# A change to a kernel

A Trainium2 kernel in raw Bass. Each change is traced through the code before it is run; then its result is given, and at the end why.

## The inputs

From the reference program:

~~~python
D_MODEL = 1024
BATCH = 1
SEQ = 512
DEPTH = 2
N_MIXERS = 2
N_POOL_LAYERS = (DEPTH + N_MIXERS - 1) // N_MIXERS
N_MLA_LAYERS = DEPTH // N_MIXERS
EXPAND = 2
POOL_WIDTH = EXPAND * D_MODEL
POOL_WINDOWS = (2, 4, 8, 16)
N_POOL_GROUPS = len(POOL_WINDOWS)
POOL_GROUP = POOL_WIDTH // N_POOL_GROUPS
N_HEADS = 16
QK_NOPE_DIM = 128
QK_ROPE_DIM = 64
QK_HEAD_DIM = QK_NOPE_DIM + QK_ROPE_DIM
V_HEAD_DIM = 128
Q_LORA_RANK = 384
KV_LORA_RANK = 256
MLA_WIDTH = N_HEADS * V_HEAD_DIM
MLA_IN_WIDTH = Q_LORA_RANK + KV_LORA_RANK + QK_ROPE_DIM + MLA_WIDTH
ROPE_THETA = 10000.0
Q_BLOCK = 128
EPS = 1e-6
DEPTH_2 = 1
CHUNK = 64
SGU_CHUNK = 128
HEAD_DIM = 64
D_ATTN = D_MODEL // 2
N_ATTN_HEADS = D_ATTN // HEAD_DIM
D_SGU = D_MODEL // 2
SGU_GROUP_DIM = 64
N_SGU_GROUPS = D_SGU // SGU_GROUP_DIM
D_MIX = D_ATTN + D_SGU
D_IN = 3 * D_ATTN + N_ATTN_HEADS + 2 * D_SGU
D_FF = -(-8 * D_MODEL // (3 * 256)) * 256
_drawn_inputs = setup_inputs
def setup_inputs(seed=0):
    out = dict(first_inputs(seed))
    for name, value in second_inputs(seed + 1).items():
        if name != "x":
            out[name + "_2"] = value
    return out
def setup_inputs(seed=0):
    import zlib
    import numpy as np
    out = dict(_drawn_inputs(seed))
    spreads = {}
    factors = {'pool_norm': 3.101,
     'pool_scale': 4.881,
     'mla_norm': 8.0,
     'mla_q_norm': 8.0,
     'mla_kv_norm': 8.0,
     'sgu_ln_g_2': 5.489,
     'sgu_ln_b_2': 32.084}
    for name, (base, spread) in spreads.items():
        noise = np.random.default_rng([zlib.crc32(name.encode()), seed]).standard_normal(out[name].shape)
        drawn = base * np.exp(spread * noise) if base else spread * noise
        out[name] = __import__('jax').numpy.asarray(drawn.astype(out[name].dtype))
    for name, factor in factors.items():
        out[name] = (out[name] * factor).astype(out[name].dtype)
    return out
~~~

## The kernel

This version passes the check below. Parts that the changes do not touch are left out, as marked.

~~~python
from contextlib import ExitStack
import numpy as np
import concourse.bass as bass
from concourse import mybir
P = 128
S = 512
NB = S // P
D = 1024
DC = D // P
POOL_W = 2048
WINDOWS = (2, 4, 8, 16)
PAD = max(WINDOWS)
PC = POOL_W // P
PG = PC // len(WINDOWS)
HEADS, NOPE, ROPE, VD = 16, 128, 64, 128
HALF = ROPE // 2
QC, KC = 384 // P, 256 // P
LC = QC + KC
MLA_SCALE = float(NOPE + ROPE) ** -0.5
GH = P // HALF
GROUPS = HEADS // GH
FOX_HEADS, FOX_D = 8, 64
FOX_PAIRS = FOX_HEADS // 2
D_ATTN = FOX_HEADS * FOX_D
SGU_G, SGU_D = 8, 64
D_SGU = SGU_G * SGU_D
AC = D_ATTN // P
SC = D_SGU // P
SGU_HALF = 64
FF = 2816
FC = FF // P
EPS = 1e-6
MASKED = -1e30
ROW = [P * b * (b + 1) // 2 for b in range(NB + 1)]
COLUMN = [sum(S - P * c for c in range(b)) for b in range(NB + 1)]
SCORE_BANK = (0, 0, 1, 2)
SCORE_AT = (0, P, 0, 0)
TWO_PI = 6.283185307179586
TWO_PI_PARTS = (6.28125, 0.0019340515136718750, 1.2556659146e-06)
ROUNDER = 12582912.0
COLUMN_SIZES = (("pool_norm", DC), ("pool_scale", PC), ("mla_norm", DC), ("q_norm", QC), ("kv_norm", KC),
                ("final_norm", DC), ("mix_norm", DC), ("out_norm", DC), ("ffn_norm", DC),
                ("final_norm_2", DC), ("b_s", SGU_G), ("inv_freq", 1), ("rope_sign", 1))
COLUMNS = {name: sum(n for _, n in COLUMN_SIZES[:i]) for i, (name, _) in enumerate(COLUMN_SIZES)}
N_COLUMNS = sum(n for _, n in COLUMN_SIZES)
TILE_SIZES = (("pool_u", PC), ("pool_z", PC), ("pool_group", PC * PG // 8), ("pool_out", PC), ("mla_in", LC + 2 + PC),
              ("heads", 5 * GROUPS), ("mla_out", PC), ("mix_qk", 8), ("mix_v", 4), ("mix_z", 8),
              ("mix_out", DC), ("ffn_up", 2 * FC), ("ffn_down", FC))
TILE = {name: sum(n for _, n in TILE_SIZES[:i]) for i, (name, _) in enumerate(TILE_SIZES)}
N_TILES = sum(n for _, n in TILE_SIZES)
RING = 4
RAW = 2
AHEAD = RING - 1
def sweep(engine, n, tail=0):
    turns = (n - tail) // RING
    for j in range(min(RING, n)):
        yield 0, j
    done = min(RING, n)
    if turns > 2:
        with engine.Fori(1, turns) as turn:
            for j in range(RING):
                yield turn, j
        done = turns * RING
    for unit in range(done, n):
        yield 0, unit
def starts(turn, j, n):
    return isinstance(turn, int) and j < n
class NormSemaphores:
    def __init__(self, sem, stage):
        self.x_ready = sem(f"{stage}_x_ready") if stage != "pool" else None
        self.xg_hi = sem(f"{stage}_xg_hi") if stage != "final" else None
        self.xg_lo = sem(f"{stage}_xg_lo") if stage != "final" else None
        self.squared = sem(f"{stage}_squared")
        self.summed = sem(f"{stage}_summed")
        self.mean = sem(f"{stage}_mean")
        self.prepared = sem(f"{stage}_prepared")
        self.inv = sem(f"{stage}_inv")
class HeadSemaphores:
    def __init__(self, sem, kind):
        self.scores = sem(f"{kind}_scores")
        self.peaks = sem(f"{kind}_peaks")
        self.exped = sem(f"{kind}_exped")
        self.transposed = sem(f"{kind}_transposed")
        self.prob_t_hi = sem(f"{kind}_prob_t_hi")
        self.prob_t_lo = sem(f"{kind}_prob_t_lo")
        self.weighted = sem(f"{kind}_weighted")
        self.out = sem(f"{kind}_out")
def build(nc, x_in, stream, columns, counts_in, positions, rows_in, w_s, w_f, spill, out):
    f32, f32r, i32 = mybir.dt.float32, mybir.dt.float32r, mybir.dt.int32
    ACT = mybir.ActivationFunctionType
    ALU = mybir.AluOpType
    X = mybir.AxisListType.X
    ctx = ExitStack()
    with ctx:
        def sem(name):
            return ctx.enter_context(nc.semaphore(name))
        def sb(name, shape, dtype=f32):
            return ctx.enter_context(nc.sbuf_tensor(name, shape, dtype))
        def place(kib, name, shape, dtype=f32):
            with ExitStack() as s:
                if kib:
                    s.enter_context(nc.sbuf_tensor(f"below_{name}", [P, int(kib * 256)], f32))
                return s.enter_context(nc.sbuf_tensor(name, shape, dtype))
        def plain(ap):
            return ap.bitcast(f32)
        raw = sb("raw", [P, RAW, 1024])
# ... lines 107 to 158 left out
        rope_q = place(108, "rope_q", [P, 2, GH, S], f32r)
# ... lines 160 to 163 left out
        turned_hi, turned_lo = (place(145 + 4 * i, f"turned_hl_{i}", [P, 2, S], f32r) for i in range(2))
# ... lines 165 to 189 left out
        bank = [ctx.enter_context(nc.psum_tensor(f"bank{b}", [P, S], f32)) for b in range(8)]
        MEAN_BANK = 7
        def col(name, k=0):
            at = COLUMNS[name] + k
            return cols[:, at:at + 1]
# ... lines 195 to 208 left out
        Y_BEFORE = {"pool_out": 0, "mla_out": PC}
        bank_done = {n: sem(f"{n}_bank_done") for n in ("pool_out", "mla_out", "mix_out", "ffn_down")}
        pos_in, angle_ready, table_done = sem("pos_in"), sem("angle_ready"), sem("table_done")
        mla_evac, lat_squared, lat_summed = sem("mla_evac"), sem("lat_squared"), sem("lat_summed")
# ... lines 213 to 217 left out
        unit_done, unit_hi, unit_evac = sem("unit_done"), sem("unit_hi"), sem("unit_evac")
        turned, turned_hi_done, turned_lo_done, rope_q_in = sem("turned"), sem("turned_hi_done"), sem("turned_lo_done"), sem("rope_q_in")
        mla, fox = HeadSemaphores(sem, "mla_head"), HeadSemaphores(sem, "fox_head")
        probs = sem("mla_head_probs")
# ... lines 222 to 235 left out
        UNITS = []
        for g in range(GROUPS):
            for j in range(GH):
                UNITS += [("k", g, j), ("q", g, j)]
                if j < 2:
                    UNITS += [("rope", g, j)]
            UNITS += [("v", g, b) for b in range(NB)]
        UNIT = {u: i for i, u in enumerate(UNITS)}
        def ends_tile(u):
            kind, g, j = u
            return kind == "rope" or (kind == "q" and j >= 2) or (kind == "v" and j == NB - 1)
        def unit_tile(u):
            kind, g, j = u
            return TILE["heads"] + 5 * g + (GH if kind == "v" else j)
        def wait_unit(engine, u):
            if ends_tile(u):
                engine.wait_ge(tile_used, unit_tile(u) + 1)
            else:
                engine.wait_ge(unit_done, sum(not ends_tile(o) for o in UNITS[:UNIT[u] + 1]))
        def hi_units(u):
            return sum(o[0] != "rope" for o in UNITS[:UNIT[u] + 1])
        block = ctx.enter_context(nc.Block())
        @block.sync
        def _(sp):
            for i in range(4):
                sp.dma_start(x[:, 2 * i:2 * i + 2, :], x_in[:, 2 * i:2 * i + 2, :]).then_inc(x_loaded[i], 16)
                if i == 0:
                    sp.dma_start(raw[:, 0, :], stream[0]).then_inc(tile_loaded[0], 16)
                if i == 3:
                    sp.dma_start(raw[:, 1, :], stream[1]).then_inc(tile_loaded[1], 16)
            for turn, j in sweep(sp, N_TILES):
                if not starts(turn, j, RAW):
                    sp.wait_ge(tile_lo, turn * RING + (j - RAW + 1))
                    sp.dma_start(raw[:, j % RAW, :], stream[turn * RING + j]).then_inc(tile_loaded[j % RAW], 16)
        @block.gpsimd
        def _(pool):
            pool.memset(ident[:], 0.0).then_inc(patterns, 1)
            pool.memset(mask[:], 0.0).then_inc(patterns, 1)
            pool.memset(upper[:], 1.0).then_inc(patterns, 1)
            pool.wait_ge(patterns, 3)
            pool.affine_select(out=ident[:], in_=ident[:], compare_op=ALU.not_equal, fill=1.0, base=0,
                               pattern=[[-1, P]], channel_multiplier=1).then_inc(patterns, 1)
            pool.affine_select(out=mask[:], in_=mask[:], compare_op=ALU.is_ge, fill=MASKED, base=0,
                               pattern=[[-1, P]], channel_multiplier=1).then_inc(patterns, 1)
            pool.affine_select(out=upper[:], in_=upper[:], compare_op=ALU.is_ge, fill=0.0, base=0,
                               pattern=[[1, P]], channel_multiplier=-1).then_inc(patterns, 1)
            for turn, j in sweep(pool, N_TILES):
                pool.wait_ge(tile_hi, turn * RING + (j + 1))
                pool.tensor_tensor(w_lo[:, j % RING, :], raw[:, j % RAW, :], plain(w_hi[:, j % RING, :]),
                                   ALU.subtract).then_inc(tile_lo, 1)
        @block.scalar
        def _(act):
            own = [0]
            def settle(instruction):
                own[0] += 1
                instruction.then_inc(asteps, 1)
                act.wait_ge(asteps, own[0])
            def split_tile(stage, turn, j):
                t = TILE[stage] + j + AHEAD
                if isinstance(turn, int) and t >= N_TILES:
                    return
                act.wait_ge(tile_loaded[t % RAW], turn * (16 * RING // RAW) + 16 * (t // RAW + 1))
                if not starts(turn, t, RING):
                    act.wait_ge(tile_used, turn * RING + (t - RING + 1))
                act.activation(w_hi[:, t % RING, :], raw[:, t % RAW, :], ACT.Copy).then_inc(tile_hi, 1)
            def norm_in(n, xg, sq, sqsum, gain, loaded=None):
                for k in range(DC):
                    if loaded:
                        act.wait_ge(loaded[k // 2], 16)
                    else:
                        act.wait_ge(n.x_ready, k + 1)
                    act.activation(xg[:, k, :], x[:, k, :], ACT.Copy, scale=gain(k)).then_inc(n.xg_hi, 1)
                    if k >= 3:
                        act.wait_ge(n.summed, k - 2)
                    act.activation(sq[:, k % 2, :] if k else sqsum[:], x[:, k, :], ACT.Square).then_inc(n.squared, 1)
            def norm_root(n):
                act.wait_ge(n.prepared, 1)
                act.activation(inv[:], mean_sq[:], ACT.Sqrt).then_inc(n.inv, 1)
# ... lines 314 to 317 left out
            act.wait_ge(cols_in, 16)
            split_tile("pool_u", 0, -3)
            norm_in(norm["pool"], pool_xg_hi, pool_sq, pool_sqsum, lambda k: col("pool_norm", k), x_loaded)
            split_tile("pool_u", 0, -2)
            split_tile("pool_u", 0, -1)
            for n in range(PC):
                split_tile("pool_u", 0, n)
                if n == 0:
                    norm_root(norm["pool"])
# ... lines 327 to 329 left out
            for n in range(PC):
                split_tile("pool_z", 0, n)
                if n == 0:
                    act.wait_ge(pooled_ready, PC)
# ... lines 334 to 339 left out
            for n in range(PC * PG // 8):
                split_tile("pool_group", 0, n)
            def out_split(stage, ready, before):
                def chunk_hi(turn, k):
                    act.wait_ge(ready, turn * RING + (k + 1))
                    if not starts(turn, k, RING):
                        act.wait_ge(tile_used, turn * RING + (TILE[stage] + k - RING + 1))
                    index = turn * RING + k
                    act.activation(y_hi[:, k % RING, :], z[:, index, :], ACT.Copy).then_inc(y_hi_done, 1)
                before()
                for k in range(AHEAD):
                    chunk_hi(0, k)
                for turn, j in sweep(act, PC, tail=AHEAD):
                    split_tile(stage, turn, j)
                    if not isinstance(turn, int) or j + AHEAD < PC:
                        chunk_hi(turn, j + AHEAD)
                    if stage == "pool_out" and isinstance(turn, int) and j == 3:
                        for i, table in enumerate((sin, cos)):
                            act.wait_ge(angle_ready, i + 1)
                            act.activation(table[:], reduced[:], ACT.Sin).then_inc(table_done, 1)
            def before_pool_out():
                act.wait_ge(tile_used, TILE["pool_out"])
                act.dma_start(pos_i[:], positions).then_inc(pos_in, 16)
            out_split("pool_out", y_ready, before_pool_out)
            norm_in(norm["mla"], mla_xg_hi, mla_sq, mla_sqsum, lambda k: col("mla_norm", k))
            act.dma_start(spill, x[:]).then_inc(x_spilled, 16)
            for u in range(LC + 2 + PC):
                split_tile("mla_in", 0, u)
                if u == 0:
                    norm_root(norm["mla"])
                if 1 <= u <= LC:
                    act.wait_ge(mla_evac, u)
                    act.activation(lat_sq[:, u - 1, :], lat[:, u - 1, :], ACT.Square).then_inc(lat_squared, 1)
                if u == LC + 2:
                    for i in range(2):
                        act.wait_ge(lat_prepared, i + 1)
                        act.activation(lat_sqsum[:, i, :], lat_sqsum[:, i, :], ACT.Sqrt).then_inc(lat_inv, 1)
                    act.wait_ge(rope_k_ready, 1)
                    act.activation(rope_k_hi[:], rope_a[:], ACT.Copy).then_inc(rope_k_hi_done, 1)
                if u == LC + 4:
                    for i in range(LC):
                        act.wait_ge(lat_ready, i + 1)
                        act.activation(lat_hi[:, i, :], lat[:, i, :], ACT.Copy).then_inc(lat_hi_done, 1)
                if u > LC + 2:
                    n = u - LC - 3
                    act.wait_ge(mla_evac, LC + 2 + n + 1)
                    act.activation(z[:, n, :], z[:, n, :], ACT.Silu).then_inc(mz_silu, 1)
            act.wait_ge(mla_evac, LC + 2 + PC)
            act.activation(z[:, PC - 1, :], z[:, PC - 1, :], ACT.Silu).then_inc(mz_silu, 1)
            def unit_high(u):
                kind, g, j = u
                if kind == "v":
                    if u == ("v", 0, 0):
                        act.wait_ge(x_spilled, 16)
                    target = v_hi
                else:
                    target = k_hi if kind == "k" else q_hi
                wait_unit(act, u)
                act.activation(target[:, j, :], bank[6 + UNIT[u] % 2][:], ACT.Copy).then_inc(unit_hi, 1)
            def prepare(g, j):
                split_tile("heads", 0, 5 * g + j)
                unit_high(("k", g, j))
                unit_high(("q", g, j))
            def turn_split(g):
                act.wait_ge(turned, 2 * g + 2)
                if g:
                    act.wait_ge(rope_q_in, 256 * g)
                for i, t in enumerate((turned_1, turned_2)):
                    act.activation(turned_hi[:, i, :], t[:], ACT.Copy).then_inc(turned_hi_done, 1)
            def rope_rows(g):
                act.wait_ge(turned_lo_done, 2 * g + 2)
                for part, source in enumerate((turned_hi, turned_lo)):
                    for i in range(2):
                        at = HALF * (2 * part + i)
                        for h in range(GH):
                            act.dma_start(plain(rope_q[at:at + HALF, g % 2, h, :]),
                                          plain(source[HALF * h:HALF * h + HALF, i, :])).then_inc(rope_q_in, 16)
            def values_high(g):
                split_tile("heads", 0, 5 * g + GH)
                for b in range(NB):
                    unit_high(("v", g, b))
            def exps(s, h, target, scale):
                for b in range(NB):
                    act.wait_ge(s.peaks, 3 * h + SCORE_BANK[b] + 1)
                    if b == 0 and h:
                        act.wait_ge(s.transposed, NB * h)
                    n = P * (b + 1)
                    act.activation(target[:, ROW[b]:ROW[b + 1]], bank[SCORE_BANK[b]][:, SCORE_AT[b]:SCORE_AT[b] + n],
                                   ACT.Exp, bias=neg_peak[:, h % 2, b:b + 1], scale=scale,
                                   accum_out=row_sum[:, h % 2, b:b + 1]).then_inc(s.exped, 1)
            def transposed_high(s, h, target):
                if h:
                    act.wait_ge(s.weighted, h)
                for b in range(NB):
                    act.wait_ge(s.transposed, NB * h + b + 1)
                    act.activation(target[:, COLUMN[b]:COLUMN[b + 1]], bank[3 + b % 2][:, 0:S - P * b],
                                   ACT.Copy).then_inc(s.prob_t_hi, 1)
            for j in range(GH):
                prepare(0, j)
                if j == 2:
                    turn_split(0)
            rope_rows(0)
            values_high(0)
            exps(mla, 0, prob, MLA_SCALE)
            for h in range(HEADS):
                g, j = h // GH + 1, h % GH
                if g < GROUPS and j == 2:
                    rope_rows(g)
                transposed_high(mla, h, prob_t_hi)
                if h + 1 < HEADS:
                    exps(mla, h + 1, prob, MLA_SCALE)
                if g < GROUPS:
                    prepare(g, j)
                    if j == 1:
                        turn_split(g)
                    if j == GH - 1:
                        values_high(g)
            def before_mla_out():
                act.wait_ge(mla.weighted, HEADS)
                act.dma_start(x[:], spill).then_inc(x_back, 16)
            out_split("mla_out", mla.out, before_mla_out)
            n = norm["mix"]
            act.dma_start(ln_g[:], rows_in[:, FOX_HEADS:FOX_HEADS + D_SGU]).then_inc(ln_in, 16)
            act.dma_start(ln_b[:], rows_in[:, FOX_HEADS + D_SGU:]).then_inc(ln_in, 16)
            for k in range(DC):
                act.wait_ge(n.x_ready, k + 1)
                act.activation(mix_xg_hi[:, k, :], x[:, k, :], ACT.Copy, scale=gain12[:, k:k + 1]).then_inc(n.xg_hi, 1)
                if k >= 3:
                    act.wait_ge(n.summed, 2 * (k - 2))
                act.activation(mix_sq[:, k % 2, 0, :] if k else mix_sqsum[:, 0, :], x[:, k, :], ACT.Square).then_inc(n.squared, 1)
                act.activation(mix_sq[:, k % 2, 1, :] if k else mix_sqsum[:, 1, :], x[:, k, :], ACT.Square,
                               scale=col("final_norm", k)).then_inc(n.squared, 1)
            act.wait_ge(n.summed, 2 * (DC - 1))
            act.dma_start(ws_raw[:], w_s).then_inc(ws_in, 16)
            for u in range(8):
                split_tile("mix_qk", 0, u)
                if u == 0:
                    act.wait_ge(n.prepared, 1)
# ... lines 478 to 486 left out
            for u in range(4):
                split_tile("mix_v", 0, u)
            act.wait_ge(ws_cut, 1)
            act.activation(ws_hi[:], ws_raw[:], ACT.Copy).then_inc(ws_hi_done, 1)
            act.wait_ge(inv_t_ready, 1)
            for b in range(NB):
                if b == NB - 1:
                    act.wait_ge(tile_used, TILE["mix_z"])
                else:
                    act.wait_ge(token_summed, b + 1)
# ... lines 497 to 500 left out
            for u in range(8):
                split_tile("mix_z", 0, u)
                if u == 4:
                    act.wait_ge(c_summed, 1)
                    act.activation(c_parts[:, 0, :], bank[6][0:FOX_HEADS, :], ACT.Copy).then_inc(c_hi_done, 1)
                if u == 6:
                    act.wait_ge(decay_ones, 1)
                    act.wait_ge(c_ready, 1)
                    for s in range(2):
                        for part in range(2):
                            act.dma_start(plain(decay_q[part:P:32, s, :]), plain(c_parts[4 * s:4 * s + 4, part, :])).then_inc(decay_in, 16)
                            act.dma_start(plain(decay_k[2 + part:P:32, s, :]), plain(c_parts[4 * s:4 * s + 4, 2 + part, :])).then_inc(decay_in, 16)
                if u in (4, 7):
                    group = (u - 4) // 3
                    for b in range(NB):
                        if b == NB - 1:
                            act.wait_ge(tile_used, TILE["mix_z"] + 4 * group + 4)
                        else:
                            act.wait_ge(token_summed, 3 * (group + 1) + b + 1)
# ... lines 520 to 532 left out
            for i, source in enumerate((zu, attn)):
# ... lines 534 to 544 left out
                for c in range(AC):
                    act.wait_ge(branch_t, AC * i + c + 1)
                    at = c + (AC if i == 0 else 0)
                    act.activation(merged_hi[:, at, :], bank[6 + c % 2][:], ACT.Copy,
                                   scale=col("out_norm", at)).then_inc(merged_hi_done, 1)
            for k in range(DC):
                split_tile("mix_out", 0, k)
            norm_in(norm["ffn"], ffn_xg_hi, ffn_sq, ffn_sqsum, lambda k: col("ffn_norm", k))
            def act_high(turn, n):
                index = turn * 2 + n
                act.wait_ge(act_ready, index + 1)
                act.activation(act_hi[:, index, :], up[:, n % 2, :], ACT.Copy).then_inc(act_hi_done, 1)
# ... lines 557 to 581 left out
        def _(dve):
            own = [0]
            def settle(instruction):
                own[0] += 1
                instruction.then_inc(steps, 1)
                dve.wait_ge(steps, own[0])
            def norm_chunk(n, k, xg_hi, xg_lo, gain, pairs):
                dve.wait_ge(n.xg_hi, k + 1)
                dve.scalar_tensor_tensor(xg_lo[:, k, :], x[:, k, :], gain(k), plain(xg_hi[:, k, :]),
                                         ALU.mult, ALU.subtract).then_inc(n.xg_lo, 1)
                if k:
                    dve.wait_ge(n.squared, len(pairs) * (k + 1))
                    if k >= 2:
                        dve.wait_ge(n.summed, len(pairs) * (k - 1))
                    for total, square in pairs:
                        dve.tensor_tensor(total, total, square(k), ALU.add).then_inc(n.summed, 1)
            def norm_mean(n, b, source_scale=1.0 / D):
                dve.wait_ge(n.mean, 1)
                settle(dve.tensor_scalar(mean_sq[:], b[:], source_scale, EPS, ALU.mult, ALU.add))
                dve.reciprocal(mean_sq[:], mean_sq[:]).then_inc(n.prepared, 1)
            def take_bank(stage, n, k):
                if k < DC - 1:
                    dve.wait_ge(bank_done[stage], k + 1)
                else:
                    dve.wait_ge(tile_used, TILE[stage] + dict(TILE_SIZES)[stage])
                dve.tensor_tensor(x[:, k, :], bank[k][:], x[:, k, :], ALU.add).then_inc(n.x_ready, 1)
            def residual(stage, name, xg_hi, xg_lo, sq, sqsum, gain):
                n = norm[name]
                for k in range(DC + 1):
                    if k < DC:
                        take_bank(stage, n, k)
                    if k:
                        norm_chunk(n, k - 1, xg_hi, xg_lo, gain, [(sqsum[:], lambda c: sq[:, c % 2, :])])
            def out_low(stage):
                for turn, j in sweep(dve, PC):
                    dve.wait_ge(y_hi_done, turn * RING + (Y_BEFORE[stage] + j + 1))
                    index = turn * RING + j
                    dve.tensor_tensor(y_lo[:, j % RING, :], z[:, index, :], plain(y_hi[:, j % RING, :]),
                                      ALU.subtract).then_inc(y_lo_done, 1)
                    if stage == "pool_out" and isinstance(turn, int) and j == 3:
                        rope_angles()
            def rope_angles():
# ... lines 624 to 626 left out
                for i, ahead in enumerate((0.0, 0.25)):
# ... lines 628 to 635 left out
                    if i:
                        settle(dve.tensor_scalar(reduced[:], reduced[:], TWO_PI / 4, None, ALU.add))
                    dve.tensor_scalar(reduced[:], reduced[:], 3.1415925, -3.1415925, ALU.min, ALU.max).then_inc(angle_ready, 1)
            dve.memset(ones[:], 1.0).then_inc(made, 1)
            dve.wait_ge(patterns, 6)
# ... lines 641 to 651 left out
            settle(dve.tensor_copy(w_f_hi[:], w_f_raw[:]))
            dve.tensor_tensor(w_f_lo[:], w_f_raw[:], plain(w_f_hi[:]), ALU.subtract).then_inc(made, 1)
            for i in range(2):
                settle(dve.memset(u_pad[:, i, 0:PAD], 0.0))
            dve.wait_ge(n.inv, 1)
            def pooled_low(c):
                dve.wait_ge(pooled_hi_done, c + 1)
                dve.tensor_tensor(pooled_lo[:, c, :], pooled[:, c % 2, :], plain(pooled_hi[:, c, :]),
                                  ALU.subtract).then_inc(pooled_lo_done, 1)
            for c in range(PC):
                window = WINDOWS[c // PG]
                u = u_pad[:, c % 2, :]
                dve.wait_ge(tile_used, TILE["pool_u"] + c + 1)
                dve.tensor_tensor(u[:, PAD:], bank[c % 4][:], inv[:], ALU.mult).then_inc(in_evac, 1)
                dve.wait_ge(in_evac, c + 1)
# ... lines 667 to 681 left out
            for c in range(PC):
                dve.wait_ge(tile_used, TILE["pool_z"] + c + 1)
                dve.tensor_tensor(z[:, c, :], bank[c % 4][:], inv[:], ALU.mult).then_inc(in_evac, 1)
                if c < 2:
                    pooled_low(PC - 2 + c)
            for c in range(PC):
                if c % 2:
                    dve.wait_ge(tile_used, TILE["pool_group"] + c // 2 + 1)
                else:
                    dve.wait_ge(half_tile, c // 2 + 1)
# ... lines 692 to 698 left out
            for u in range(LC + 2 + PC):
                dve.wait_ge(tile_used, TILE["mla_in"] + u + 1)
                source = bank[u % 4][:]
                if u < LC:
                    dve.tensor_tensor(lat[:, u, :], source, inv[:], ALU.mult).then_inc(mla_evac, 1)
                elif u == LC:
                    dve.wait_ge(table_done, 2)
                    dve.tensor_tensor(rope_a[:], source, cos[:], ALU.mult).then_inc(mla_evac, 1)
                elif u == LC + 1:
                    dve.scalar_tensor_tensor(rope_b[:], source, col("rope_sign"), sin[:], ALU.mult, ALU.mult).then_inc(mla_evac, 1)
                    dve.wait_ge(mla_evac, LC + 2)
                    settle(dve.tensor_tensor(rope_a[:], rope_a[:], rope_b[:], ALU.add))
# ... lines 711 to 720 left out
                else:
                    dve.tensor_tensor(z[:, u - LC - 2, :], source, inv[:], ALU.mult).then_inc(mla_evac, 1)
                if u == LC + 2:
                    for i, width in enumerate((QC * P, KC * P)):
                        dve.wait_ge(lat_mean, i + 1)
                        settle(dve.tensor_scalar(lat_sqsum[:, i, :], bank[6 + i][:], 1.0 / width, EPS, ALU.mult, ALU.add))
                        dve.reciprocal(lat_sqsum[:, i, :], lat_sqsum[:, i, :]).then_inc(lat_prepared, 1)
                if u == LC + 3:
# ... lines 729 to 732 left out
                    dve.wait_ge(rope_k_hi_done, 1)
                    dve.tensor_tensor(rope_k_lo[:], rope_a[:], plain(rope_k_hi[:]), ALU.subtract).then_inc(rope_k_lo_done, 1)
                if u == LC + 5:
                    for c in range(LC):
                        dve.wait_ge(lat_hi_done, c + 1)
                        dve.tensor_tensor(lat_lo[:, c, :], lat[:, c, :], plain(lat_hi[:, c, :]), ALU.subtract).then_inc(lat_lo_done, 1)
            def unit_low(u):
                kind, g, j = u
                hi, lo = {"k": (k_hi, k_lo), "q": (q_hi, q_lo), "v": (v_hi, v_lo)}[kind]
                dve.wait_ge(unit_hi, hi_units(u))
                dve.tensor_tensor(lo[:, j, :], bank[6 + UNIT[u] % 2][:], plain(hi[:, j, :]), ALU.subtract).then_inc(unit_evac, 1)
            def turn_half(g, j):
                u = ("rope", g, j)
                source = bank[6 + UNIT[u] % 2][:]
                wait_unit(dve, u)
                if j == 0:
                    if g:
                        dve.wait_ge(turned_lo_done, 2 * g)
                        dve.wait_ge(turned_hi_done, 2 * g)
                    settle(dve.tensor_tensor(turned_1[:], source, cos[:], ALU.mult))
                    dve.tensor_tensor(turned_2[:], source, sin[:], ALU.mult).then_inc(unit_evac, 1)
                else:
                    settle(dve.tensor_tensor(rope_t[:], source, sin[:], ALU.mult))
                    dve.tensor_tensor(turned_1[:], turned_1[:], rope_t[:], ALU.subtract).then_inc(turned, 1)
                    dve.wait_ge(turned, 2 * g + 1)
                    dve.tensor_tensor(rope_t[:], source, cos[:], ALU.mult).then_inc(unit_evac, 1)
                    dve.wait_ge(unit_evac, UNIT[u] + 1)
                    dve.tensor_tensor(turned_2[:], turned_2[:], rope_t[:], ALU.add).then_inc(turned, 1)
            def turned_low(g):
                for i, t in enumerate((turned_1, turned_2)):
                    dve.wait_ge(turned_hi_done, 2 * g + i + 1)
                    dve.tensor_tensor(turned_lo[:, i, :], t[:], plain(turned_hi[:, i, :]), ALU.subtract).then_inc(turned_lo_done, 1)
            def peaks(s, h, scale):
                for i, blocks in enumerate(((0, 1), (2,), (3,))):
                    dve.wait_ge(s.scores, 3 * h + i + 1)
                    for b in blocks:
                        t = dve.reduce_max(peak[:, h % 2, b:b + 1], bank[i][:, SCORE_AT[b]:SCORE_AT[b] + P * (b + 1)], X)
                    settle(t)
                    if h >= 2:
                        dve.wait_ge(s.exped, NB * (h - 1))
                    dve.tensor_scalar(neg_peak[:, h % 2, blocks[0]:blocks[-1] + 1], peak[:, h % 2, blocks[0]:blocks[-1] + 1],
                                      -scale, None, ALU.mult).then_inc(s.peaks, 1)
            def normalise(h):
                dve.wait_ge(mla.exped, NB * (h + 1))
                settle(dve.reciprocal(inv_sum[:, h % 2, :], row_sum[:, h % 2, :]))
                for b in range(NB):
                    dve.tensor_scalar(prob[:, ROW[b]:ROW[b + 1]], prob[:, ROW[b]:ROW[b + 1]], inv_sum[:, h % 2, b:b + 1],
                                      None, ALU.mult).then_inc(probs, 1)
            def transposed_low(s, h, hi, lo):
                for b in range(NB):
                    dve.wait_ge(s.prob_t_hi, NB * h + b + 1)
                    dve.tensor_tensor(lo[:, COLUMN[b]:COLUMN[b + 1]], bank[3 + b % 2][:, 0:S - P * b],
                                      plain(hi[:, COLUMN[b]:COLUMN[b + 1]]), ALU.subtract).then_inc(s.prob_t_lo, 1)
            def values_low(g):
                for b in range(NB):
                    unit_low(("v", g, b))
            for j in range(GH):
                unit_low(("k", 0, j))
                unit_low(("q", 0, j))
                if j < 2:
                    turn_half(0, j)
                if j == 2:
                    turned_low(0)
            values_low(0)
            peaks(mla, 0, MLA_SCALE)
            normalise(0)
            for h in range(HEADS):
                g, j = h // GH + 1, h % GH
                transposed_low(mla, h, prob_t_hi, prob_t_lo)
                if h + 1 < HEADS:
                    peaks(mla, h + 1, MLA_SCALE)
                dve.wait_ge(mla.weighted, h + 1)
                dve.wait_ge(mz_silu, h + 1)
                dve.tensor_tensor(z[:, h, :], bank[5][:], z[:, h, :], ALU.mult).then_inc(mla.out, 1)
                if g < GROUPS:
                    unit_low(("k", g, j))
                if h + 1 < HEADS:
                    normalise(h + 1)
                if g < GROUPS:
                    unit_low(("q", g, j))
                    if j < 2:
                        turn_half(g, j)
                    if j == 1:
                        turned_low(g)
                    if j == GH - 1:
                        values_low(g)
            out_low("mla_out")
            n = norm["mix"]
            dve.wait_ge(x_back, 16)
            pairs = [(mix_sqsum[:, i, :], lambda c, i=i: mix_sq[:, c % 2, i, :]) for i in range(2)]
            for k in range(DC + 1):
                if k < DC:
                    take_bank("mla_out", n, k)
                if k:
                    norm_chunk(n, k - 1, mix_xg_hi, mix_xg_lo, lambda c: gain12[:, c:c + 1], pairs)
            dve.wait_ge(n.mean, 1)
            settle(dve.tensor_scalar(mean_sq[:], bank[6][:], 1.0 / D, EPS, ALU.mult, ALU.add))
            dve.reciprocal(mean_sq[:], mean_sq[:]).then_inc(n.prepared, 1)
            dve.wait_ge(n.inv, 1)
            dve.wait_ge(n.mean, 2)
            settle(dve.tensor_tensor(mean_sq[:], bank[7][:], inv_1[:], ALU.mult))
            settle(dve.tensor_tensor(mean_sq[:], mean_sq[:], inv_1[:], ALU.mult))
            settle(dve.tensor_scalar(mean_sq[:], mean_sq[:], 1.0 / D, EPS, ALU.mult, ALU.add))
            dve.reciprocal(mean_sq[:], mean_sq[:]).then_inc(n.prepared, 1)
            dve.wait_ge(n.inv, 2)
            dve.tensor_tensor(inv[:], inv[:], inv_1[:], ALU.mult).then_inc(inv_both, 1)
            dve.wait_ge(inv_both, 1)
            def qk_low(u):
                hi, lo = (fq_hi, fq_lo) if u < 4 else (fk_hi, fk_lo)
                dve.wait_ge(qk_hi, u + 1)
                dve.tensor_tensor(lo[:, u % 4, :], qk_t[:, u % 2, :], plain(hi[:, u % 4, :]), ALU.subtract).then_inc(qk_lo, 1)
            for u in range(8):
                dve.wait_ge(tile_used, TILE["mix_qk"] + u + 1)
                if u >= 2:
                    qk_low(u - 2)
# ... lines 848 to 858 left out
                if u == 2:
                    dve.memset(plain(decay_q[:]), 1.0)
                    dve.memset(plain(decay_k[:]), 1.0).then_inc(decay_ones, 1)
            qk_low(6)
            qk_low(7)
            dve.wait_ge(inv_t_ready, 1)
            for b in range(NB):
                dve.wait_ge(fv_hi_done, b + 1)
                dve.scalar_tensor_tensor(fv_lo[:, b, :], bank[b][:], inv_t[:, b:b + 1], plain(fv_hi[:, b, :]),
                                         ALU.mult, ALU.subtract).then_inc(fv_lo_done, 1)
            dve.wait_ge(ws_hi_done, 1)
            dve.tensor_tensor(ws_lo[:], ws_raw[:], plain(ws_hi[:]), ALU.subtract).then_inc(ws_lo_done, 1)
            dve.wait_ge(f_summed, 1)
            for b in range(NB):
                t = dve.scalar_tensor_tensor(gate[:, b, :], bank[5][:, 8 * b:8 * b + 8], inv_t[:, b:b + 1], b_f[:],
                                             ALU.mult, ALU.add)
            settle(t)
            dve.scalar_tensor_tensor(gate_abs[:], gate[:], -1.0, gate[:], ALU.mult, ALU.max).then_inc(gate_abs_ready, 1)
            settle(dve.tensor_scalar(gate[:], gate[:], 0.0, None, ALU.min))
            dve.wait_ge(gate_log, 1)
            dve.tensor_tensor(log_f[:], gate[:], gate_abs[:], ALU.subtract).then_inc(log_f_ready, 1)
            dve.wait_ge(c_hi_done, 1)
            settle(dve.tensor_tensor(c_parts[:, 1, :], bank[6][0:FOX_HEADS, :], plain(c_parts[:, 0, :]), ALU.subtract))
            dve.tensor_scalar(c_parts[:, 2:4, :], plain(c_parts[:, 0:2, :]), -1.0, None, ALU.mult).then_inc(c_ready, 1)
            for b in range(NB):
                dve.wait_ge(z_gelu, NB + b + 1)
# ... lines 885 to 894 left out
            for b in range(NB):
                dve.wait_ge(zvn_hi_done, b + 1)
                dve.tensor_tensor(zvn_lo[:, b, :], zv[:, b, :], plain(zvn_hi[:, b, :]), ALU.subtract).then_inc(zvn_lo_done, 1)
            peaks(fox, 0, 1.0)
            for h in range(FOX_HEADS):
# ... lines 900 to 912 left out
            for i, source in enumerate((zu, attn)):
# ... lines 914 to 917 left out
                for b in range(NB):
                    dve.tensor_scalar(source[:, b, :], source[:, b, :], branch_inv[:, i, b:b + 1], None, ALU.mult).then_inc(branch_scaled, 1)
                for c in range(AC):
                    at = c + (AC if i == 0 else 0)
                    dve.wait_ge(merged_hi_done, AC * i + c + 1)
                    dve.scalar_tensor_tensor(merged_lo[:, at, :], bank[6 + c % 2][:], col("out_norm", at),
                                             plain(merged_hi[:, at, :]), ALU.mult, ALU.subtract).then_inc(merged_lo_done, 1)
            residual("mix_out", "ffn", ffn_xg_hi, ffn_xg_lo, ffn_sq, ffn_sqsum, lambda k: col("ffn_norm", k))
            norm_mean(norm["ffn"], bank[MEAN_BANK])
            dve.wait_ge(norm["ffn"].inv, 1)
            def act_low(turn, n):
                index = turn * 2 + n
                dve.wait_ge(act_hi_done, index + 1)
                dve.tensor_tensor(act_lo[:, index, :], up[:, n % 2, :], plain(act_hi[:, index, :]), ALU.subtract).then_inc(act_lo_done, 1)
            for turn, j in sweep(dve, 2 * FC):
                dve.wait_ge(tile_used, turn * RING + (TILE["ffn_up"] + j + 1))
                n = j // 2
                if j % 2 == 0:
# ... lines 936 to 960 left out
        def _(pe):
            def three(target, a_hi, a_lo, b_hi, b_lo, start, stop):
                pe.matmul(target, a_hi, b_hi, start=start, stop=False)
                pe.matmul(target, a_hi, b_lo, start=False, stop=False)
                return pe.matmul(target, a_lo, b_hi, start=False, stop=stop)
            def wblock(t, i, width=P):
                return w_hi[:, t % RING, width * i:width * (i + 1)], w_lo[:, t % RING, width * i:width * (i + 1)]
            def wait_tile(turn, t):
                pe.wait_ge(tile_lo, turn * RING + (t + 1))
            def projection(stage, turn, j, b, xg_hi, xg_lo, xg_lo_done=None):
                t = TILE[stage] + j
                wait_tile(turn, t)
                for k in range(DC):
                    if xg_lo_done is not None:
                        pe.wait_ge(xg_lo_done, k + 1)
                    last = three(b[:], *wblock(t, k), xg_hi[:, k, :], xg_lo[:, k, :], k == 0, k == DC - 1)
                last.then_inc(tile_used, 1)
            def mean(sem_in, value, total, b, sem_out):
                pe.wait_ge(sem_in, value)
                pe.matmul(b[:], ones[:], total, start=True, stop=True).then_inc(sem_out, 1)
            def out_product(stage, chunks, chunk_lo, lo_sem, lo_value, tail=1, free=()):
                for turn, j in sweep(pe, chunks, tail=tail):
                    t = TILE[stage] + j
# ... lines 984 to 1025 left out
            for u in range(LC + 2 + PC):
# ... lines 1027 to 1031 left out
                if u == LC + 2:
                    for i in range(2):
                        mean(lat_summed, i + 1, lat_sqsum[:, i, :], bank[6 + i], lat_mean)
            def unit(u):
                kind, g, j = u
                i = UNIT[u]
# ... lines 1038 to 1053 left out
            def causal_mask(target, b):
                return pe.matmul(target[:, P * b:P * (b + 1)], ident_r[:], mask_r[:], start=False, stop=True)
            def scores_mla(h):
                g, j = divmod(h, GH)
                pe.wait_ge(unit_evac, UNIT[("q", g, j)] + 1)
                if j == 0:
                    pe.wait_ge(rope_q_in, 256 * (g + 1))
                for b in range(NB):
                    i, at, n = SCORE_BANK[b], SCORE_AT[b], P * (b + 1)
# ... lines 1063 to 1070 left out
                    if b:
                        last.then_inc(mla.scores, 1)
            def transposes(s, h, source, ready, value):
                pe.wait_ge(ready, value)
                for b in range(NB):
                    if NB * h + b >= 2:
                        pe.wait_ge(s.prob_t_lo, NB * h + b - 1)
                    for q in range(b, NB):
                        last = pe.transpose(bank[3 + b % 2][:, P * (q - b):P * (q - b + 1)],
                                            source[:, ROW[q] + P * b:ROW[q] + P * (b + 1)], ident[:])
                    last.then_inc(s.transposed, 1)
            def weigh_mla(h):
                if h:
                    pe.wait_ge(mla.out, h)
                j = h % GH
                pe.wait_ge(unit_evac, UNIT[("v", h // GH, NB - 1)] + 1)
                for b in range(NB):
                    pe.wait_ge(mla.prob_t_lo, NB * h + b + 1)
                    a = slice(VD * j, VD * (j + 1))
                    r = slice(COLUMN[b], COLUMN[b + 1])
                    last = three(bank[5][:, P * b:S], v_hi[:, b, a], v_lo[:, b, a], prob_t_hi[:, r], prob_t_lo[:, r],
                                 b == 0, b == NB - 1)
                last.then_inc(mla.weighted, 1)
            def prepare(g, j):
                unit(("k", g, j))
                unit(("q", g, j))
                if j < 2:
                    unit(("rope", g, j))
                if j == GH - 1:
                    for b in range(NB):
                        unit(("v", g, b))
# ... lines 1102 to 1181 left out
            def weigh_fox(h):
                if h:
                    pe.wait_ge(fox.out, h)
                a = slice(FOX_D * h, FOX_D * (h + 1))
                pe.wait_ge(fox.prob_t_lo, NB * (h + 1))
                for q in range(NB):
                    target = bank[5][:, FOX_D * q:FOX_D * (q + 1)]
                    for b in range(q + 1):
                        at = COLUMN[b] + P * (q - b)
                        last = three(target, f_prob_t_hi[:, at:at + P], f_prob_t_lo[:, at:at + P],
                                     fv_hi[:, b, a], fv_lo[:, b, a], b == 0, b == q)
                last.then_inc(fox.weighted, 1)
# ... lines 1194 to 1232 left out
def kernel(x, positions, pool_norm, pool_w_in, pool_w_group, pool_scale, pool_w_out, mla_norm, mla_w_in,
# ... lines 1234 to 1246 left out
    stream = np.zeros((N_TILES, P, 8 * P), np.float32)
    def put(tile, at, part):
        stream[tile, :, at:at + part.shape[1]] = part
    def rows(w, k):
        return w[P * k:P * (k + 1)]
    def outputs(tile, w, at=0):
        for k in range(w.shape[0] // P):
            put(tile, at + P * k, rows(w, k))
# ... lines 1255 to 1270 left out
        at = LC * P + ROPE + P * n
# ... lines 1272 to 1289 left out
    for name, first, at in (("mix_v", 0, 2 * D_ATTN), ("mix_z", 0, gates + FOX_HEADS), ("mix_z", 4, gates + FOX_HEADS + D_SGU)):
# ... lines 1291 to 1295 left out
    def as_columns(v):
        return v.reshape(-1, P).T
    inv_freq = (1.0 / (10000.0 ** (np.arange(0, ROPE, 2, dtype=np.float32) / np.float32(ROPE)))).astype(np.float32)
    sign = np.repeat(np.array([-1, 1, -1, 1], np.float32), HALF)
    columns = np.concatenate([as_columns(v) for v in (
        pool_norm, pool_scale, mla_norm, mla_q_norm, mla_kv_norm, final_norm, mix_norm, out_norm, ffn_norm,
        final_norm_2, b_s, np.tile(inv_freq, GH), sign)], axis=1)
    counts = np.tile((1.0 / np.arange(1, PAD + 1)).astype(np.float32), (P, 1))
    lines = np.tile(np.concatenate([b_f, ln_g, ln_b]), (P, 1))
    w_f = w_in[:, gates:gates + FOX_HEADS].reshape(DC, P, FOX_HEADS).transpose(1, 0, 2).reshape(P, -1)
    arrays = {
# ... lines 1307 to 1310 left out
        "positions_in": np.tile(positions, (P, 1)),
# ... lines 1312 to 1317 left out
    args = [nc.dram_tensor(k, v.shape, mybir.dt.from_np(v.dtype), kind="ExternalInput").ap() for k, v in arrays.items()]
    spill = nc.dram_tensor("spill", (P, DC, S), mybir.dt.float32, kind="Internal").ap()
    out = nc.dram_tensor("out", (P, DC, S), mybir.dt.float32, kind="ExternalOutput").ap()
# ... lines 1321 to 1324 left out
~~~

## The check

Each version is built for the chip and then run in the instruction-level simulator with its race detector on. The run must end, and the outputs must be finite and agree with the reference within bounds. A version can fail by a data race, a semaphore race, a deadlock, NaN or inf, wrong values, a read of memory that it has not written, or a refusal by the build. The simulator fills memory that was never written with NaN and refuses most reads of bytes that still belong to an earlier tile.

## Change 1, to the kernel above

~~~diff
--- before.py
+++ after.py
@@ -51,13 +51,13 @@
 RING = 4
 RAW = 2
 AHEAD = RING - 1
-def sweep(engine, n, tail=0):
-    turns = (n - tail) // RING
-    for j in range(min(RING, n)):
-        yield 0, j
-    done = min(RING, n)
-    if turns > 2:
-        with engine.Fori(1, turns) as turn:
+def sweep(engine, n, tail=0, first=0):
+    turn_1, turns = max(1, -(-first // RING)), (n - tail) // RING
+    done = min(turn_1 * RING, n)
+    for unit in range(first, done):
+        yield 0, unit
+    if turns > turn_1 + 1:
+        with engine.Fori(turn_1, turns) as turn:
             for j in range(RING):
                 yield turn, j
         done = turns * RING
@@ -263,10 +263,26 @@
                     sp.dma_start(raw[:, 0, :], stream[0]).then_inc(tile_loaded[0], 16)
                 if i == 3:
                     sp.dma_start(raw[:, 1, :], stream[1]).then_inc(tile_loaded[1], 16)
-            for turn, j in sweep(sp, N_TILES):
+            def load(turn, j):
                 if not starts(turn, j, RAW):
                     sp.wait_ge(tile_lo, turn * RING + (j - RAW + 1))
                     sp.dma_start(raw[:, j % RAW, :], stream[turn * RING + j]).then_inc(tile_loaded[j % RAW], 16)
+            def rope_rows(g):
+                sp.wait_ge(turned_lo_done, 2 * g + 2)
+                for part, source in enumerate((turned_hi, turned_lo)):
+                    for i in range(2):
+                        at = HALF * (2 * part + i)
+                        for h in range(GH):
+                            sp.dma_start(plain(rope_q[at:at + HALF, g % 2, h, :]),
+                                         plain(source[HALF * h:HALF * h + HALF, i, :])).then_inc(rope_q_in, 16)
+            for turn, j in sweep(sp, TILE["heads"]):
+                load(turn, j)
+            for g in range(GROUPS):
+                for i in range(5):
+                    load(0, TILE["heads"] + 5 * g + i)
+                rope_rows(g)
+            for turn, j in sweep(sp, N_TILES, first=TILE["mla_out"]):
+                load(turn, j)
         @block.gpsimd
         def _(pool):
             pool.memset(ident[:], 0.0).then_inc(patterns, 1)
@@ -397,8 +413,8 @@
                 wait_unit(act, u)
                 act.activation(target[:, j, :], bank[6 + UNIT[u] % 2][:], ACT.Copy).then_inc(unit_hi, 1)
             def prepare(g, j):
+                unit_high(("k", g, j))
                 split_tile("heads", 0, 5 * g + j)
-                unit_high(("k", g, j))
                 unit_high(("q", g, j))
             def turn_split(g):
                 act.wait_ge(turned, 2 * g + 2)
@@ -406,18 +422,11 @@
                     act.wait_ge(rope_q_in, 256 * g)
                 for i, t in enumerate((turned_1, turned_2)):
                     act.activation(turned_hi[:, i, :], t[:], ACT.Copy).then_inc(turned_hi_done, 1)
-            def rope_rows(g):
-                act.wait_ge(turned_lo_done, 2 * g + 2)
-                for part, source in enumerate((turned_hi, turned_lo)):
-                    for i in range(2):
-                        at = HALF * (2 * part + i)
-                        for h in range(GH):
-                            act.dma_start(plain(rope_q[at:at + HALF, g % 2, h, :]),
-                                          plain(source[HALF * h:HALF * h + HALF, i, :])).then_inc(rope_q_in, 16)
             def values_high(g):
-                split_tile("heads", 0, 5 * g + GH)
                 for b in range(NB):
                     unit_high(("v", g, b))
+                    if b == 0:
+                        split_tile("heads", 0, 5 * g + GH)
             def exps(s, h, target, scale):
                 for b in range(NB):
                     act.wait_ge(s.peaks, 3 * h + SCORE_BANK[b] + 1)
@@ -438,13 +447,10 @@
                 prepare(0, j)
                 if j == 2:
                     turn_split(0)
-            rope_rows(0)
             values_high(0)
             exps(mla, 0, prob, MLA_SCALE)
             for h in range(HEADS):
                 g, j = h // GH + 1, h % GH
-                if g < GROUPS and j == 2:
-                    rope_rows(g)
                 transposed_high(mla, h, prob_t_hi)
                 if h + 1 < HEADS:
                     exps(mla, h + 1, prob, MLA_SCALE)
@@ -801,14 +807,12 @@
                 transposed_low(mla, h, prob_t_hi, prob_t_lo)
                 if h + 1 < HEADS:
                     peaks(mla, h + 1, MLA_SCALE)
+                    normalise(h + 1)
                 dve.wait_ge(mla.weighted, h + 1)
                 dve.wait_ge(mz_silu, h + 1)
                 dve.tensor_tensor(z[:, h, :], bank[5][:], z[:, h, :], ALU.mult).then_inc(mla.out, 1)
                 if g < GROUPS:
                     unit_low(("k", g, j))
-                if h + 1 < HEADS:
-                    normalise(h + 1)
-                if g < GROUPS:
                     unit_low(("q", g, j))
                     if j < 2:
                         turn_half(g, j)
~~~

### Trace

1. The hunks in order.
   - `sweep` gains `first`. It sets the first looped turn `turn_1` and the range of peeled units.
   - The sync block wraps its load in `load(turn, j)` and gains `rope_rows(g)` (16 DMAs into `rope_q`, semaphores `turned_lo_done` and `rope_q_in`). It loads in three stretches: below `TILE["heads"]`, the heads tiles five at a time with `rope_rows(g)` after each five, then from `TILE["mla_out"]`. It touches `raw`, `tile_lo`, `tile_loaded`.
   - Scalar `prepare`: `unit_high(("k", g, j))` now comes before `split_tile` (banks 6 and 7, `k_hi`, `w_hi`).
   - Scalar `rope_rows` is removed. In `values_high` the split moves after value block 0.
   - Scalar, before and in the main loop: both calls of `rope_rows` are gone.
   - Vector: `normalise(h + 1)` moves before the wait on `mla.weighted` (`prob`, `inv_sum`, `row_sum`, `probs`).

2. Constants. PC = 16, PG = 4, LC = 5, GH = 128 // 32 = 4, GROUPS = 4. The tile bases are pool_u 0, pool_z 16, pool_group 32, pool_out 40, mla_in 56 (23 tiles), heads 79 (20), mla_out 99, mix_qk 115, mix_v 123, mix_z 127, mix_out 135, ffn_up 143, ffn_down 187, end 209.

3. Does the new `sweep` cover every unit once? With first = 0, `turn_1` = max(1, 0) = 1, `done` = min(4, n), and the loop condition becomes `turns > 2`, as before. For `sweep(sp, 79)`, turns = 19. The peeled units are 0 to 3, the loop runs turns 1 to 18 (units 4 to 75), and 76, 77, 78 follow. For `first=99`, turn_1 = 25 and done = 100, so unit 99 is peeled. Turns = 52, so the loop runs 25 to 51 (units 100 to 207), and then 208. The heads stretch gives 79 to 98. All 209 tiles are loaded once, in order. The waits agree too: unit 100 waits `tile_lo` >= 25*4 + (0 - 2 + 1) = 99, so tile 98, the previous holder of slot 0, is consumed. Coverage is sound.

4. Do the `starts` tests still hold? `load(0, 79)` has j = 79, and 79 < 2 is false, so the DMA is issued with wait `tile_lo` >= 78. The slot is 79 % 2 = 1. Inside the Fori `turn` is not an int, so the test is false. Tiles 0 and 1 are skipped because they are loaded at the top. This closes.

5. The new sync stream blocks on `sp.wait_ge(turned_lo_done, 2 * g + 2)` between groups. At g = 0 the queue has issued tiles 79, 80, 81, 82, 83, and then waits for `turned_lo_done` >= 2. Tile 84 is `load(0, TILE["heads"] + 5 * 1 + 0)`, which comes only after `rope_rows(0)`. Question: does anything leading to `turned_lo_done` = 2 need tile 84?

6. Backwards from that wait. `turned_lo_done` is incremented by `turned_low(0)` on the vector engine, after `dve.wait_ge(turned_hi_done, 2 * g + i + 1)`, that is 1 and 2. `turned_hi_done` is incremented only in the scalar `turn_split(0)`. The scalar stream is
   `for j in range(GH): prepare(0, j); if j == 2: turn_split(0)`.
   So `turn_split(0)` follows all of `prepare(0, 2)` in the scalar program, and an engine-side wait inside `prepare(0, 2)` blocks it.

7. `prepare(0, 2)` runs `unit_high(("k", 0, 2))`, then `split_tile("heads", 0, 5 * g + j)` with j = 2. In `split_tile`, `t = TILE[stage] + j + AHEAD` = 79 + 2 + 3 = 84. The wait is `act.wait_ge(tile_loaded[t % RAW], turn * (...) + 16 * (t // RAW + 1))`, so `tile_loaded[0]` >= 16 * 43 = 688.
   The split order agrees: the last mla_in split, u = 22, is tile 56 + 22 + 3 = 81; j = 0 gives 82, j = 1 gives 83, j = 2 gives 84.

8. What value can `tile_loaded[0]` hold? The even tiles issued before the blocking wait are 0, 2, ..., 82, which is 42 loads, so 42 * 16 = 672. The next increment comes from tile 84. 672 < 688, so the scalar engine stops there. In the printed code only the sync block reads `stream` into `raw`, and its whole body is printed.

9. Can the wait be met by some other path? The vector engine may reach `turned_low(0)` but finds `turned_hi_done` = 0. `turned` reaches 2 if the rope units complete, which needs no tile after 83, so `turn_half` is not the obstacle. The ring is:
   sync waits `turned_lo_done` 2 -> vector waits `turned_hi_done` 1 -> scalar is before `turn_split(0)`, waiting `tile_loaded[0]` 688 -> sync must issue tile 84, behind its own wait.
   No member has another source, and the ring depends on no timing. Before the change the sync queue held only loads, with no waits but those on `tile_lo`, so tile 84 could be loaded once tile 82 had been consumed; the scalar engine issued the rope DMAs after `prepare(0, 3)`. That closed the dependency, and the new placement opens it into a cycle.

10. Is the position reached at all? `prepare(0, 0)` waits for unit ("k", 0, 0), which uses heads tile 79, already split at mla_in u = 20. Its split of tile 82 needs `tile_used` >= 79, met by earlier work. Tile 83 needs `tile_used` >= 80. That tile ends with unit ("rope", 0, 0), scheduled in the tensor `prepare(0, 0)`. The body of `unit` is partly left out and is not guessed at, but its order in `prepare` is printed: k, q, rope. The vector engine frees banks with `unit_low` and `turn_half` in the same order. Nothing found earlier blocks, and any earlier block would also be a hang.

11. Moving `unit_high(k)` before the split: ("k", 0, 2) needs `unit_done`, which counts units not ending a tile, and its weights are tile 81, split earlier. It does not need tile 84. This order is not the cause: with either order tile 84's wait precedes `turn_split(0)`.

12. `values_high(0)` would split tile 79 + 4 + 3 = 86 after block 0. It is not reached. The DMAs of `rope_rows` are the same transfers on another HWDGE issuer, 4 * 4 = 16 per group at 16 each, total 256, matching `rope_q_in` 256 * (g + 1). The Trainium skill's DMA page says sync and scalar issue onto the same SDMA engines, with the completion semaphore giving order, so moving them is legal.

13. `normalise(h + 1)` early: it waits `mla.exped` >= 4 * (h + 2). The scalar engine issues `exps(h + 1)` right after `transposed_high(h)`, and `exps` waits `mla.transposed` >= 4 * (h + 1) before overwriting `prob`. The vector `transposed_low(h)` and `peaks(h + 1)` precede `normalise`. None of these needs `mla.out` of h, except through `mla.weighted`, already met for h - 1. This part closes and is not reached anyway.

14. Weighing. Step 9's ring is certain on every schedule and lies in the first heads group, before the altered `normalise` ever runs. No race, unwritten read or illegal operand was found before it. The forecast is that the sync, scalar and vector queues stop at `turned_lo_done` 2, `tile_loaded[0]` 688 and `turned_hi_done` 1, with the tensor and GpSimd queues stopping behind them.

Verdict before the run: it deadlocks (chance of passing: 2 in 100).

### Result

The version deadlocked.

~~~text
DeadlockException: Deadlock detected!
simulate(): machine quiescent with 18 timeline(s) still parked — deadlock:
  core 0 I-120: parked on SemWait { wait: SyncWait { sync_type: semaphore, id: 189, ant_name: Some("turned_lo_done"), wait_mode: sem_ge_imm, wait_value: Some(2), wait_reg: None }, receive_overhead_ns: 0 }
  core 0 I-2635: parked on SemWait { wait: SyncWait { sync_type: semaphore, id: 185, ant_name: Some("unit_hi"), wait_mode: sem_ge_imm, wait_value: Some(6), wait_reg: None }, receive_overhead_ns: 7 }
  core 0 I-293: parked on SemWait { wait: SyncWait { sync_type: semaphore, id: 102, ant_name: Some("tile_hi"), wait_mode: sem_ge_reg, wait_value: None, wait_reg: Some("Pool_tmp_290") }, receive_overhead_ns: 35 }
[cut]
~~~

## Trying a fix

Step 9 names the ring. I-120 is sync at `turned_lo_done` 2, before tile 84. I-2635 is vector in `unit_low(("q", 0, 2))` at `unit_hi` 6, earlier than step 9 placed it. I-293 is GpSimd at `tile_hi`; the rest is cut. Tile 84 must load before `rope_rows(0)`.

~~~diff
--- before.py
+++ after.py
@@ -276,11 +276,11 @@
                             sp.dma_start(plain(rope_q[at:at + HALF, g % 2, h, :]),
                                          plain(source[HALF * h:HALF * h + HALF, i, :])).then_inc(rope_q_in, 16)
-            for turn, j in sweep(sp, TILE["heads"]):
+            for turn, j in sweep(sp, TILE["heads"] + 1):
                 load(turn, j)
             for g in range(GROUPS):
                 for i in range(5):
-                    load(0, TILE["heads"] + 5 * g + i)
+                    load(0, TILE["heads"] + 5 * g + i + 1)
                 rope_rows(g)
-            for turn, j in sweep(sp, N_TILES, first=TILE["mla_out"]):
+            for turn, j in sweep(sp, N_TILES, first=TILE["mla_out"] + 1):
                 load(turn, j)
         @block.gpsimd
~~~

The stretches become 0 to 79, 80 to 99 and 100 to 208, each tile once. Tile 84 waits `tile_lo` 83, supplied by `prepare(0, 0)`. In later groups the extra tile needs only the split in `prepare(g, 0)`, before `turn_split(g)`. The earlier `normalise` also closes on the printed waits. The remaining risk is a tensor-queue wait or an aliased buffer in left-out lines, which the first deadlock would have hidden. Chance of passing: 86 in 100.

The patched version passed the check.

The run confirms that loading one tile further before each `rope_rows(g)` cures the fault; the patched version was not run on a chip. All of the change stays. The extra load's wait on `tile_lo` is met by the GpSimd subtract of a tile whose split precedes `turn_split(g)`, so at most that subtract is newly ahead of the rope DMAs. "Tile 84 must load before `rope_rows(0)`" is too strong: calling both `turn_split(0)` and `turned_low(0)` at `j == 1` would also break the ring.

## Why change 1 failed

An in-order queue must not wait for an increment that needs, through any engine, work which the same queue issues behind that wait; the rule comes from the code. Before the change the scalar queue issued the rope DMAs and the sync queue the tile loads, so no tile load stood behind the wait on `turned_lo_done`. The Trainium skill's DMA page puts such waits on the issuing sequencer, so a chip would hang too (not run).

The trace in hindsight. The forecast was right, and steps 7 and 8 decided it: 688 needed against 672.

Step 9's "vector waits `turned_hi_done` 1" is false, as is step 14's stop at "`turned_hi_done` 1": the vector engine stops earlier, because `unit_low(("q", 0, 2))` precedes `turned_low(0)`. Step 9's "The vector engine may reach `turned_low(0)`" fails for the same reason.

Step 10 rested partly on the left-out body of `unit`; the parked waits confirm that this point was reached. The early `normalise` of step 13 stands in the patched version, as do the new `sweep` and the DMAs moved to sync.

To carry over. When DMAs with a wait are moved onto an in-order queue that also loads a ring, find the last load issued before that wait and check that every engine leading to the awaited semaphore, through all its earlier waits, needs no later load.
